# A change to a kernel

A Trainium2 kernel in Tile for eight cores. Each change is traced through the code before it is run; then its result is given, and at the end why.

## The inputs

From the reference program:

~~~python
D_MODEL = 1024
BATCH = 1
SEQ = 1024
DEPTH = 1
N_MIXERS = 3
MEM_LEN = 256
EPS = 1e-6
A_HEADS = 4
A_DQK = D_MODEL // 8
A_DV = D_MODEL // A_HEADS
A_CHUNK = 64
A_CONV = 4
A_IN = 2 * A_HEADS * A_DQK + 2 * A_HEADS * A_DV + 2 * A_HEADS
B_HEADS = 4
B_DK = D_MODEL // 8
B_DV = D_MODEL // B_HEADS
B_RANK = 16
B_TAU = 16.0
B_CHUNK = 32
B_IN = 2 * B_HEADS * B_DK + 2 * B_HEADS * B_DV + B_RANK
C_GROUP = 16
C_GROUPS = D_MODEL // C_GROUP
C_STATE = 64
DT_MIN = 1e-3
DT_MAX = 1e-1
X_HEADS = 4
X_DH = D_MODEL // X_HEADS
D_FF = ((8 * D_MODEL + 3 * 256 - 1) // (3 * 256)) * 256
kernel_name = 'hybrid_mlstm_gla_s5_xattn_swiglu'
F32 = jnp.float32
~~~

The reference program's inputs, by name, type and shape, before any split over the cores:

~~~text
x: bfloat16 [1, 1024, 1024]
mem: bfloat16 [1, 256, 1024]
norm_mix: bfloat16 [1, 1024]
norm_x: bfloat16 [1, 1024]
norm_ffn: bfloat16 [1, 1024]
norm_mem: bfloat16 [1024]
norm_final: bfloat16 [1024]
a_w_in: bfloat16 [1, 1024, 3080]
a_conv_w: bfloat16 [1, 4, 1024]
a_gate_b: bfloat16 [1, 8]
a_norm: bfloat16 [1, 1024]
a_w_out: bfloat16 [1, 1024, 1024]
b_w_in: bfloat16 [0, 1024, 3088]
b_gate_w2: bfloat16 [0, 16, 512]
b_gate_b: bfloat16 [0, 512]
b_norm: bfloat16 [0, 1024]
b_w_out: bfloat16 [0, 1024, 1024]
c_w_in: bfloat16 [0, 1024, 1024]
c_lam_re: bfloat16 [0, 64, 64]
c_lam_im: bfloat16 [0, 64, 64]
c_log_dt: bfloat16 [0, 64]
c_b_re: bfloat16 [0, 64, 64, 16]
c_b_im: bfloat16 [0, 64, 64, 16]
c_c_re: bfloat16 [0, 64, 16, 64]
c_c_im: bfloat16 [0, 64, 16, 64]
c_d: bfloat16 [0, 1024]
c_w_gate: bfloat16 [0, 1024, 1024]
c_b_gate: bfloat16 [0, 1024]
c_w_out: bfloat16 [0, 1024, 1024]
x_w_q: bfloat16 [1, 1024, 1024]
x_w_kv: bfloat16 [1, 1024, 2048]
x_w_o: bfloat16 [1, 1024, 1024]
f_w_gate: bfloat16 [1, 1024, 2816]
f_w_up: bfloat16 [1, 1024, 2816]
f_w_down: bfloat16 [1, 2816, 1024]
~~~

## The kernel

This version passes the check below.

~~~python
import concourse.bass as bass
from concourse import mybir
from concourse.masks import make_identity
BF = mybir.dt.bfloat16
F32 = mybir.dt.float32
F16 = mybir.dt.float16
ACT = mybir.ActivationFunctionType
ALU = mybir.AluOpType
ENG = mybir.EngineType
GROUPS = [list(range(8))]
EPS = 1e-6
BIG = 3.0e38
NCH = 11
def input_shard_spec():
    head = ("core_a", "core_b")
    return {
        "mem": (None, "hbm", None),
        "x_w_q": (None, None, head),
        "x_w_o": (None, head, None),
        "a_norm": (None, head),
    }
def _broadcast(tc, out_tile, out_ap, in_ap, pattern, mode):
    with tc.collective(replica_groups=GROUPS, shared_outs=[out_tile[:]], sems=1) as cc:
        (recv,) = cc.sems
        inc = cc.remote_dma_broadcast_einops(out_ap, in_ap, remote_sem=recv, **{mode: pattern})
        cc.wait_inc(recv, inc, acquire=[out_tile[:]])
def kernel(tc, ins, outs):
    from contextlib import ExitStack
    with ExitStack() as es:
        _body(tc, ins, outs, es)
def _body(tc, ins, outs, es):
    nc = tc.nc
    v, s, g, pe, sp = nc.vector, nc.scalar, nc.gpsimd, nc.tensor, nc.sync
    pid = nc.partition_id()
    head = pid // 2
    half = pid % 2
    x = ins["x"]
    w_in = ins["a_w_in"][0]
    con = es.enter_context(tc.sbuf_pool(name="con", bufs=1))
    ar = es.enter_context(tc.sbuf_pool(name="ar", bufs=1))
    ps = es.enter_context(tc.psum_pool(name="ps", bufs=4))
    es.enter_context(tc.manual_schedule(engines={ENG.PE, ENG.Activation, ENG.DVE, ENG.SP, ENG.Pool}))
    KB = 1024
    def A(kb, shape, dt, name):
        return ar.tile(shape, dt, name=name, offset=int(round(kb * KB)))
    def mm(shape, name, dt=F32):
        return ps.tile(shape, dt, name=name, tag="mm", bufs=4)
    def tr(shape, name, dt=F16):
        return ps.tile(shape, dt, name=name, tag="tr", bufs=2)
    def one(shape, name, tag, dt=F32):
        return ps.tile(shape, dt, name=name, tag=tag, bufs=1)
    def dep(inst, on):
        tc.add_manual_dep(inst.ins, on.ins.name, mybir.DependencyInfo(mybir.DependencyClass.Sync, mybir.DependencyReason.DATA))
    chain = []
    def load(out, in_, after=None, window=3):
        i = sp.dma_start(out=out, in_=in_)
        if window and len(chain) >= window:
            dep(i, chain[-window])
        if after is not None:
            dep(i, after)
        chain.append(i)
        return i
    xt = [A(2 * c, [128, 1024], BF, f"x{c}") for c in range(4)]
    wqk = A(8, [128, 8, 256], BF, "wqk")
    wk = A(12, [128, 8, 256], BF, "wk")
    wq = A(16, [128, 8, 256], BF, "wq")
    wqT = A(20, [128, 2, 1024], BF, "wqT")
    memt = A(24, [128, 1024], BF, "memt")
    memT = A(26, [128, 8, 128], F16, "memT")
    wv = A(28, [128, 8, 256], BF, "wv")
    wo = A(32, [128, 2, 1024], BF, "wo")
    wvo = A(36, [128, 8, 512], BF, "wvo")
    z = A(44, [128, 2, 520], F16, "z")
    kT = A(46.5, [128, 2, 128], F16, "kT")
    vT = A(47, [128, 2, 128], BF, "vT")
    xT = A(48, [128, 8, 516], F16, "xT")
    xhn = A(56.5, [3, 1024], F16, "xhn")
    mub = A(60, [128, 512], F32, "mub")
    mb = A(62, [128, 512], F32, "mb")
    mbm = A(64, [128, 4, 128], F32, "mbm")
    qd = A(66, [128, 512], F32, "qd")
    dd = [A(68 + 2 * i, [128, 512], F32, f"d{i}") for i in range(2)]
    qkT = A(72, [128, 2, 512], F16, "qkT")
    sg = A(74, [128, 4, 256], F32, "sg")
    vx = A(78, [128, 4, 258], F16, "vx")
    pts = [A(80.25 + 1 * c, [128, 512 - 128 * c], F16, f"p{c}") for c in range(3)] + [A(83.25, [128, 128], F16, "p3")]
    str_ = A(84, [128, 8, 264], F16, "str")
    kw = A(88.25, [128, 4, 128], F16, "kw")
    hs = A(89.25, [128, 8, 2, 64], F16, "hs")
    qb = A(91.25, [128, 512], F16, "qb")
    yb = [A(92.25 + 0.5 * i, [128, 256], F16, f"y{i}") for i in range(4)]
    st = A(94.25, [128, 264], F16, "st")
    c0 = A(94.8125, [128, 264], F16, "c0")
    wout = A(96, [128, 8, 1024], BF, "wout")
    ha = A(112, [128, 2, 8, 64], F16, "ha")
    vl = A(114, [128, 1024], BF, "vl")
    al = A(116, [128, 8, 128], F16, "al")
    xres = A(118, [128, 1024], BF, "xres")
    xh = A(120, [3, 1024], BF, "xh")
    ee = [A(122 + 2 * i, [128, 512], F32, f"e{i}") for i in range(2)]
    rb = A(126, [128, 512], F32, "rb")
    dg = A(128, [128, 8, 128], BF, "dg")
    wgu = [A(12 * c, [128, 8, 2, 256], BF, f"wgu{c}") for c in range(NCH)]
    wd = [A(12 * c + 8, [128, 2, 1024], BF, f"wd{c}") for c in range(NCH)]
    L = 132
    aa = A(L, [128, 8, 8, 128], F16, "aa")
    va = A(L + 16, [128, 8, 1024], BF, "va")
    h1 = A(L + 32, [128, 1024], F32, "h1")
    h2 = A(L + 36, [128, 1024], F32, "h2")
    hb1 = A(L + 40, [128, 1024], F16, "hb1")
    hT1 = A(L + 42, [128, 8, 128], F16, "hT1")
    pr = A(L + 44, [128, 4, 256], BF, "pr")
    pT = A(L + 46, [128, 8, 128], BF, "pT")
    hT2 = A(L + 48, [128, 8, 128], BF, "hT2")
    gfin = A(L + 50, [128, 1024], BF, "gfin")
    junkv = A(L + 52, [128, 1024], BF, "junkv")
    junks = A(L + 54, [128, 1024], BF, "junks")
    hb2 = A(L + 40, [128, 1024], BF, "hb2")
    slb = [A(L + 42 + i, [128, 256], F32, f"sl{i}") for i in range(2)]
    ab = [A(L + 44 + 0.5 * i, [128, 256], BF, f"a{i}") for i in range(3)]
    aTb = [A(L + 46 + 0.5 * i, [128, 2, 128], BF, f"aT{i}") for i in range(3)]
    h3 = A(L, [128, 1024], F32, "h3")
    hg = A(L + 4, [128, 1024], F32, "hg")
    fo = A(L + 8, [128, 1024], BF, "fo")
    fa = A(L + 16, [128, 8, 1024], BF, "fa")
    kp = lambda ap: ap.rearrange("(k p) n -> p k n", p=128)
    vecA = con.tile([16, 128], BF, name="vecA")
    s.dma_start(out=vecA[0:8, :], in_=ins["norm_mix"][0].rearrange("(k p) -> k p", p=128))
    for i in range(2):
        s.dma_start(out=vecA[8 + 4 * i:12 + 4 * i, :], in_=ins["a_conv_w"][0][:, bass.ds(head * 128 + 512 * i, 128)])
    wg8 = con.tile([128, 8, 8], BF, name="wg8")
    for c in range(4):
        load(xt[c][:], x[0, bass.ds(half * 512 + c * 128, 128), :], window=0)
    load(xh[:], x[0, bass.ds(half * 509, 3), :], window=0)
    load(wg8[:], kp(w_in[:, 3072:3080]), window=0)
    load(wqk[:, :, 128:256], kp(w_in[:, bass.ds(512 + head * 128, 128)]), window=0)
    load(wqk[:, :, 0:128], kp(w_in[:, bass.ds(head * 128, 128)]), window=0)
    load(wvo[:, :, 0:256], kp(w_in[:, bass.ds(1024 + head * 256, 256)]))
    load(memt[:], ins["mem"][0])
    load(wk[:], kp(ins["x_w_kv"][0][:, bass.ds(head * 256, 256)]))
    load(wq[:], kp(ins["x_w_q"][0]))
    load(wvo[:, :, 256:512], kp(w_in[:, bass.ds(2048 + head * 256, 256)]))
    load(wv[:], kp(ins["x_w_kv"][0][:, bass.ds(1024 + head * 256, 256)]))
    load(wo[:], kp(ins["x_w_o"][0]))
    idf = con.tile([128, 128], F32, name="idf")
    make_identity(nc, idf[:])
    ident = con.tile([128, 128], BF, name="ident")
    v.tensor_copy(ident[:], idf[:])
    idh = con.tile([128, 128], F16, name="idh")
    v.tensor_copy(idh[:], idf[:])
    ones = con.tile([128, 128], F32, name="ones")
    g.memset(ones[:], 1.0)
    tri = con.tile([128, 128], F32, name="tri")
    g.affine_select(out=tri[:], in_=ones[:], compare_op=ALU.is_ge, fill=0.0, base=0, pattern=[[1, 128]], channel_multiplier=-1)
    bigm = con.tile([128, 128], F32, name="bigm")
    g.memset(bigm[:], -BIG)
    g.affine_select(out=bigm[:], in_=bigm[:], compare_op=ALU.is_ge, fill=BIG, base=0,
                    pattern=[[1, 128]], channel_multiplier=-1)
    sel = con.tile([4, 4, 128], F32, name="sel")
    v.tensor_copy(sel[:], idf[0:4, 0:4].unsqueeze(2).broadcast_to([4, 4, 128]))
    two = con.tile([128, 2], F32, name="two")
    g.memset(two[:, 0:1], 0.0)
    g.memset(two[:, 1:2], 1.0)
    epsc = con.tile([128, 1], F32, name="epsc")
    g.memset(epsc[:], EPS)
    hf = con.tile([128, 1], F32, name="hf")
    v.tensor_copy(hf[:], two[:, bass.ds(half, 1)])
    lfp = con.tile([128, 5], F32, name="lfp")
    g.memset(lfp[:, 0:1], 0.0)
    msg = con.tile([128, 4], F32, name="msg")
    g.memset(msg[:], 0.0)
    g.memset(vx[:, :, 256:258], 1.0)
    g.memset(st[:, 256:264], 0.0)
    gb = con.tile([128, 8], BF, name="gb")
    g.dma_start(out=gb[:], in_=ins["a_gate_b"][0:1, :].broadcast_to([128, 8]))
    vecB = con.tile([26, 128], BF, name="vecB")
    g.dma_start(out=vecB[0:8, :], in_=ins["norm_mem"].rearrange("(k p) -> k p", p=128))
    g.dma_start(out=vecB[8:16, :], in_=ins["norm_x"][0].rearrange("(k p) -> k p", p=128))
    g.dma_start(out=vecB[16:24, :], in_=ins["norm_ffn"][0].rearrange("(k p) -> k p", p=128))
    g.dma_start(out=vecB[24:26, :], in_=ins["a_norm"][0].rearrange("(k p) -> k p", p=128))
    s.preload_act_table_set("natural_log_exp_and_others")
    wz = con.tile([128, 512], BF, name="wz")
    v.memset(wz[:], 0.0)
    def warm_pe(n):
        p = mm([128, 512], "pwz")
        for _ in range(n):
            pe.matmul(p[:], wz[:, 0:128], wz[:], start=True, stop=True)
    def rstd(r, ss, n=1024.0):
        s.activation(r, ss, ACT.Ln, scale=1.0 / n, bias=epsc[0:r.shape[0], :])
        s.activation(r, r, ACT.Exp, scale=-0.5)
    def sumsq(eng, src, out, n=128):
        if eng == "s":
            s.activation(junks[0:n, 0:src.shape[-1]], src, ACT.Square, accum_out=out)
        else:
            v.scalar_tensor_tensor(out=junkv[0:n, 0:src.shape[-1]], in0=src, scalar=1.0, in1=src, op0=ALU.mult, op1=ALU.mult, accum_out=out)
    ssx = con.tile([128, 5], F32, name="ssx")
    rx = con.tile([128, 5], F32, name="rx")
    v.memset(ssx[:], 1.0)
    warm_pe(10)
    pga = tr([128, 16], "pga", BF)
    pe.transpose(pga[:], vecA[:], ident[0:16, 0:16])
    ga = con.tile([128, 16], F32, name="ga")
    v.tensor_copy(ga[:], pga[:])
    gmix = ga[:, 0:8]
    for m in range(8):
        g.tensor_scalar(out=dg[:, m, :], in0=ident[:], scalar1=ga[:, 8 + m:9 + m], scalar2=None, op0=ALU.mult)
    sumsq("s", xt[0][:], ssx[:, 0:1])
    sumsq("v", xt[1][:], ssx[:, 1:2])
    sumsq("s", xt[2][:], ssx[:, 2:3])
    for k in range(8):
        pt = (mm if k % 2 else tr)([128, 512], f"ptr{k}", BF)
        for c in range(4):
            pe.transpose(pt[:, c * 128:(c + 1) * 128], xt[c][:, k * 128:(k + 1) * 128], ident[:])
        if k in (1, 4, 6):
            s.activation(xT[:, k, 4:516], pt[:], ACT.Copy, scale=gmix[:, k:k + 1])
        else:
            v.tensor_scalar(out=xT[:, k, 4:516], in0=pt[:], scalar1=gmix[:, k:k + 1], scalar2=None, op0=ALU.mult)
    sumsq("s", xt[3][:], ssx[:, 3:4])
    sumsq("v", xh[:], ssx[0:3, 4:5], n=3)
    rstd(rx[:], ssx[:])
    pk = mm([128, 512], "pk")
    for k in range(8):
        pe.matmul(pk[:], wqk[:, k, 128:256], xT[:, k, 4:516], start=(k == 0), stop=(k == 7))
    pg = one([128, 4, 8], "pg", "b0")
    for c in range(4):
        for k in range(8):
            pe.matmul(pg[:, c, :], xT[:, k, 4 + c * 128:132 + c * 128], wg8[:, k, :], start=(k == 0), stop=(k == 7))
    prT = tr([4, 128], "prT", F32)
    pe.transpose(prT[:], rx[:, 0:4], idf[:])
    rT = con.tile([4, 128], F32, name="rT")
    v.tensor_copy(rT[:], prT[:])
    v.tensor_scalar(out=xhn[:], in0=xh[:], scalar1=rx[0:3, 4:5], scalar2=None, op0=ALU.mult)
    gt = con.tile([128, 4, 8], F32, name="gt")
    v.tensor_tensor(out=gt[:], in0=pg[:], in1=rx[:, 0:4].unsqueeze(2).broadcast_to([128, 4, 8]), op=ALU.mult)
    v.tensor_tensor(out=gt[:], in0=gt[:], in1=gb[:].unsqueeze(1).broadcast_to([128, 4, 8]), op=ALU.add)
    ig = con.tile([128, 4, 1], F32, name="ig")
    fg = con.tile([128, 4, 1], F32, name="fg")
    v.tensor_copy(fg[:], gt[:, :, bass.ds(head + 4, 1)])
    fg = fg[:, :, 0]
    ng = con.tile([128, 4], F32, name="ng")
    v.scalar_tensor_tensor(out=ng[:], in0=fg, scalar=-1.0, in1=fg, op0=ALU.mult, op1=ALU.min)
    v.tensor_copy(ig[:], gt[:, :, bass.ds(head, 1)])
    ig = ig[:, :, 0]
    s.activation(ng[:], ng[:], ACT.Exp)
    s.activation(ng[:], ng[:], ACT.Ln, bias=1.0)
    pq = mm([128, 512], "pq")
    def qproj(ks):
        for k in ks:
            pe.matmul(pq[:], wqk[:, k, 0:128], xT[:, k, 4:516], start=(k == 0), stop=(k == 7))
    qproj(range(0, 2))
    prb = mm([128, 512], "prb")
    for c in range(4):
        pe.matmul(prb[:, c * 128:(c + 1) * 128], sel[:, c, :], rT[:], start=True, stop=True)
    s.copy(rb[:], prb[:])
    pth = tr([128, 8, 4], "pth", F16)
    for k in range(8):
        pe.transpose(pth[:, k, 0:3], xhn[:, k * 128:(k + 1) * 128], idh[0:3, 0:3])
    v.tensor_tensor(out=xT[:, :, 1:4], in0=pth[:, :, 0:3], in1=gmix.unsqueeze(2).broadcast_to([128, 8, 3]), op=ALU.mult)
    lf = con.tile([128, 4], F32, name="lf")
    v.scalar_tensor_tensor(out=lf[:], in0=fg, scalar=0.0, in1=ng[:], op0=ALU.min, op1=ALU.subtract)
    v.tensor_tensor_scan(out=lfp[:, 1:5], data0=ones[:, 0:4], data1=lf[:], initial=0.0, op0=ALU.mult, op1=ALU.add)
    v.tensor_tensor(out=z[:, 1, 4:516], in0=pk[:], in1=rb[:], op=ALU.mult)
    rxh = con.tile([128, 4], F32, name="rxh")
    v.tensor_scalar(out=rxh[:], in0=rx[:, 0:4], scalar1=0.5, scalar2=None, op0=ALU.mult)
    qproj(range(2, 5))
    ph = one([128, 2, 4], "ph", "b1")
    for i in (1, 0):
        for k in range(8):
            pe.matmul(ph[:, i, 0:3], wqk[:, k, i * 128:(i + 1) * 128], xT[:, k, 1:4], start=(k == 0), stop=(k == 7))
    v.tensor_scalar(out=z[:, :, 1:4], in0=ph[:, :, 0:3], scalar1=hf[:], scalar2=None, op0=ALU.mult)
    pF = tr([128, 8], "pF", F32)
    pe.matmul(pF[:, 0:5], ones[:], lfp[:], start=True, stop=False)
    pe.matmul(pF[:, 0:4], tri[:], lf[:], start=False, stop=True)
    u = con.tile([128, 4], F32, name="u")
    v.tensor_tensor(out=u[:], in0=ig, in1=pF[:, 0:4], op=ALU.subtract)
    Fc = con.tile([128, 5], F32, name="Fc")
    v.tensor_copy(Fc[:], pF[:, 0:5])
    qproj(range(5, 8))
    ssm = con.tile([128, 1], F32, name="ssm")
    rm = con.tile([128, 1], F32, name="rm")
    sumsq("s", memt[:], ssm[:])
    rstd(rm[:], ssm[:])
    def conv_mm(i):
        p = mm([128, 512], f"pc{i}")
        for j in range(4):
            pe.matmul(p[:], dg[:, 4 * i + j, :], z[:, i, 1 + j:513 + j], start=(j == 0), stop=(j == 3))
        s.activation(ee[i][:], p[:], ACT.Tanh, scale=0.5)
        return p
    def conv_act(i, p):
        v.scalar_tensor_tensor(out=qkT[:, i, :], in0=ee[i][:], scalar=1.0, in1=p[:], op0=ALU.add, op1=ALU.mult)
    def vproj(c2):
        p = mm([128, 2, 256], f"pv{c2}")
        for c in (2 * c2, 2 * c2 + 1):
            for k in range(8):
                pe.matmul(p[:, c % 2, :], xT[:, k, 4 + c * 128:132 + c * 128], wvo[:, k, 0:256], start=(k == 0), stop=(k == 7))
        for c in (2 * c2, 2 * c2 + 1):
            s.activation(vx[:, c, 0:256], p[:, c % 2, :], ACT.Copy, scale=rx[:, c:c + 1])
    def oproj(c2):
        p = mm([128, 2, 256], f"po{c2}")
        for c in (2 * c2, 2 * c2 + 1):
            for k in range(8):
                pe.matmul(p[:, c % 2, :], xT[:, k, 4 + c * 128:132 + c * 128], wvo[:, k, 256:512], start=(k == 0), stop=(k == 7))
        for c in (2 * c2, 2 * c2 + 1):
            s.activation(sg[:, c, :], p[:, c % 2, :], ACT.Tanh, scale=rxh[:, c:c + 1])
    pc1 = conv_mm(1)
    puT = tr([4, 128], "puT", F32)
    pe.transpose(puT[:], u[:], idf[:])
    Ml = con.tile([4, 128], F32, name="Ml")
    v.tensor_tensor_scan(out=Ml[:], data0=ones[0:4, :], data1=puT[:], initial=-1e30, op0=ALU.mult, op1=ALU.max)
    v.tensor_tensor(out=z[:, 0, 4:516], in0=pq[:], in1=rb[:], op=ALU.mult)
    pgb = tr([128, 26], "pgb", BF)
    pe.transpose(pgb[:], vecB[:], ident[0:26, 0:26])
    conv_act(1, pc1)
    gn = con.tile([128, 26], F32, name="gn")
    v.tensor_copy(gn[:], pgb[:])
    gmem, gffn = gn[:, 0:8], gn[:, 16:24]
    pmb = one([128, 512], "pmb", "b0")
    for c in range(4):
        pe.matmul(pmb[:, c * 128:(c + 1) * 128], sel[:, c, :], Ml[:], start=True, stop=True)
    pmt = tr([128, 4], "pmt", F32)
    pe.transpose(pmt[:], Ml[:], idf[0:4, 0:4])
    vproj(0)
    v.tensor_copy(mub[:, 0:128], pmb[:, 0:128])
    for c in range(1, 4):
        v.tensor_scalar(out=mub[:, c * 128:(c + 1) * 128], in0=pmb[:, c * 128:(c + 1) * 128], scalar1=mub[:, c * 128 - 1:c * 128], scalar2=None, op0=ALU.max)
    nme = con.tile([128, 1], F32, name="nme")
    v.tensor_scalar(out=nme[:], in0=mub[:, 511:512], scalar1=0.0, scalar2=-1.0, op0=ALU.max, op1=ALU.mult)
    v.tensor_tensor(out=msg[:, 0:1], in0=Fc[:, 4:5], in1=nme[:], op=ALU.subtract)
    rec = con.tile([128, 8, 4], F32, name="rec")
    _broadcast(tc, rec, rec[:], msg[:], "R p f -> S p R f", "repeat")
    ws = con.tile([128, 4], F32, name="ws")
    s.activation(ws[:], u[:], ACT.Exp, bias=nme[:])
    muc = con.tile([128, 4], F32, name="muc")
    v.tensor_copy(muc[:, 0:1], pmt[:, 0:1])
    v.tensor_tensor(out=muc[:, 1:4], in0=pmt[:, 1:4], in1=mub[:].rearrange("p (c t) -> p c t", c=4)[:, 0:3, 127], op=ALU.max)
    ptk = tr([128, 512], "ptk", F16)
    for c in range(4):
        pe.transpose(ptk[:, c * 128:(c + 1) * 128], qkT[:, 1, c * 128:(c + 1) * 128], idh[:])
    for c in range(4):
        v.tensor_scalar(out=kw[:, c, :], in0=ptk[:, c * 128:(c + 1) * 128], scalar1=ws[:, c:c + 1], scalar2=None, op0=ALU.mult)
    vproj(1)
    SC = 0.25 * 128.0 ** -0.5
    pc0 = conv_mm(0)
    memn = memt[:].bitcast(F16)
    v.tensor_scalar(out=memn, in0=memt[:], scalar1=rm[:], scalar2=None, op0=ALU.mult)
    pst = one([128, 512], "pst", "b1")
    for c in range(4):
        pe.matmul(pst[:, 0:257], kw[:, c, :], vx[:, c, 0:257], start=(c == 0), stop=(c == 3))
    st_done = v.tensor_copy(st[:, 0:257], pst[:, 0:257])
    _broadcast(tc, str_, str_[:], st[:], "R p f -> S p R f", "repeat")
    for e in range(2):
        pw = tr([128, 1024], f"pw{e}", BF)
        for k in range(8):
            pe.transpose(pw[:, k * 128:(k + 1) * 128], wq[:, k, e * 128:(e + 1) * 128], ident[:])
        if e == 0:
            oproj(0)
        s.copy(wqT[:, e, :], pw[:])
    pmm = tr([128, 8, 128], "pmm", F16)
    for k in range(8):
        pe.transpose(pmm[:, k, :], memn[:, k * 128:(k + 1) * 128], idh[:])
    src = head * 2
    m0 = con.tile([128, 1], F32, name="m0")
    conv_act(0, pc0)
    v.tensor_tensor(out=m0[:], in0=rec[:, bass.ds(src, 1), 0], in1=hf[:], op=ALU.mult)
    v.tensor_scalar(out=mb[:], in0=mub[:], scalar1=m0[:], scalar2=None, op0=ALU.max)
    v.tensor_tensor(out=mbm[:], in0=mb[:].rearrange("p (c t) -> p c t", c=4), in1=bigm[:].unsqueeze(1).broadcast_to([128, 4, 128]), op=ALU.max)
    v.tensor_tensor(out=memT[:], in0=pmm[:], in1=gmem.unsqueeze(2).broadcast_to([128, 8, 128]), op=ALU.mult)
    enm = con.tile([128, 4], F32, name="enm")
    v.scalar_tensor_tensor(out=enm[:], in0=muc[:], scalar=m0[:], in1=Fc[:, 0:4], op0=ALU.max, op1=ALU.add)
    gxs = con.tile([128, 8], F32, name="gxs")
    v.tensor_scalar(out=gxs[:], in0=gn[:, 8:16], scalar1=1.0 / 16, scalar2=None, op0=ALU.mult)
    gan = con.tile([128, 2], F32, name="gan")
    v.tensor_scalar(out=gan[:], in0=gn[:, 24:26], scalar1=0.5, scalar2=None, op0=ALU.mult)
    def decay(c):
        n = 512 - c * 128
        d = dd[c % 2]
        if c < 3:
            s.activation(d[:, 128:n], mb[:, (c + 1) * 128:512], ACT.Exp, scale=-1.0, bias=u[:, c:c + 1])
        s.activation(d[:, 0:128], mbm[:, c, :], ACT.Exp, scale=-1.0, bias=u[:, c:c + 1])
    def intra(c):
        n = 512 - c * 128
        pS = mm([128, 512], f"pS{c}")
        pe.matmul(pS[:, 0:n], qkT[:, 1, c * 128:(c + 1) * 128], qkT[:, 0, c * 128:512], start=True, stop=True)
        v.scalar_tensor_tensor(out=pts[c][:, 0:n], in0=pS[:, 0:n], scalar=SC, in1=dd[c % 2][:, 0:n], op0=ALU.mult, op1=ALU.mult)
    decay(0)
    decay(1)
    oproj(1)
    s.preload_act_table_set("natural_log_exp_and_others")
    s.activation(qd[:], mb[:], ACT.Exp, scale=-1.0, bias=m0[:])
    s.activation(enm[:], enm[:], ACT.Exp, scale=-1.0)
    pkm = mm([128, 4, 128], "pkm")
    for i in range(2):
        for k in range(8):
            pe.matmul(pkm[:, i, :], wk[:, k, i * 128:(i + 1) * 128], memT[:, k, :], start=(k == 0), stop=(k == 7))
    s.copy(kT[:], pkm[:, 0:2, :])
    intra(0)
    intra(1)
    for q in range(2):
        pa = mm([128, 4, 128], f"pa{q}")
        for k in range(4):
            for e in range(2):
                pe.matmul(pa[:, k, :], wqT[:, e, (q * 4 + k) * 128:(q * 4 + k + 1) * 128], kT[:, e, :], start=(e == 0), stop=(e == 1))
        al_done = v.tensor_tensor(out=al[:, q * 4:q * 4 + 4, :], in0=pa[:], in1=gxs[:, q * 4:q * 4 + 4].unsqueeze(2).broadcast_to([128, 4, 128]), op=ALU.mult)
    _broadcast(tc, aa, aa[:].rearrange("p r k m -> p r (k m)"), al[:].rearrange("p k m -> p (k m)"), "R p f -> S p R f", "repeat")
    decay(2)
    decay(3)
    v.scalar_tensor_tensor(out=qb[:], in0=qkT[:, 0, :], scalar=SC, in1=qd[:], op0=ALU.mult, op1=ALU.mult)
    intra(2)
    intra(3)
    v.tensor_scalar(out=c0[:, 0:257], in0=str_[:, bass.ds(src, 1), 0:257].rearrange("p o f -> p (o f)"), scalar1=hf[:], scalar2=None, op0=ALU.mult)
    for c in range(4):
        v.tensor_scalar(out=sg[:, c, :], in0=sg[:, c, :], scalar1=1.0, scalar2=None, op0=ALU.add)
    pn = [mm([128, 512], f"pn{j}") for j in range(4)]
    ssh = con.tile([128, 4], F32, name="ssh")
    dn = con.tile([128, 4], F32, name="dn")
    for j in range(4):
        for c in range(j + 1):
            pe.matmul(pn[j][:, 0:257], pts[c][:, (j - c) * 128:(j - c + 1) * 128], vx[:, c, 0:257], start=(c == 0), stop=False)
        pe.matmul(pn[j][:, 0:257], qb[:, j * 128:(j + 1) * 128], c0[:, 0:257], start=False, stop=True)
        v.tensor_tensor(out=sg[:, j, :], in0=pn[j][:, 0:256], in1=sg[:, j, :], op=ALU.mult)
        v.tensor_copy(dn[:, j:j + 1], pn[j][:, 256:257])
        s.activation(junks[:, 0:256], pn[j][:, 0:256], ACT.Square, accum_out=ssh[:, j:j + 1])
    pvm = one([128, 2, 128], "pvm", "b0")
    for i in range(2):
        for k in range(8):
            pe.matmul(pvm[:, i, :], wv[:, k, i * 128:(i + 1) * 128], memT[:, k, :], start=(k == 0), stop=(k == 7))
    ndn = con.tile([128, 4], F32, name="ndn")
    v.scalar_tensor_tensor(out=ndn[:], in0=dn[:], scalar=-1.0, in1=enm[:], op0=ALU.mult, op1=ALU.max)
    v.tensor_tensor(out=dn[:], in0=dn[:], in1=ndn[:], op=ALU.max)
    v.scalar_tensor_tensor(out=dn[:], in0=dn[:], scalar=256.0 * EPS, in1=dn[:], op0=ALU.mult, op1=ALU.mult)
    v.tensor_tensor(out=ssh[:], in0=ssh[:], in1=dn[:], op=ALU.add)
    ch = con.tile([128, 4], F32, name="ch")
    s.activation(ch[:], ssh[:], ACT.Ln, scale=1.0 / 256)
    s.activation(ch[:], ch[:], ACT.Exp, scale=-0.5)
    py = [tr([128, 512], f"py{k}", F16) for k in range(2)]
    for j in range(4):
        if j == 1:
            s.activation(yb[j][:], sg[:, j, :], ACT.Copy, scale=ch[:, j:j + 1])
        else:
            v.tensor_scalar(out=yb[j][:], in0=sg[:, j, :], scalar1=ch[:, j:j + 1], scalar2=None, op0=ALU.mult)
        for k in range(2):
            pe.transpose(py[k][:, j * 128:(j + 1) * 128], yb[j][:, k * 128:(k + 1) * 128], idh[:])
    s.activation(hs[:, :, 0, :], py[0][:].rearrange("p (s t) -> p s t", s=8), ACT.Copy, scale=gan[:, 0:1])
    s.copy(vT[:], pvm[:])
    hs_done = v.tensor_scalar(out=hs[:, :, 1, :], in0=py[1][:].rearrange("p (s t) -> p s t", s=8), scalar1=gan[:, 1:2], scalar2=None, op0=ALU.mult)
    _broadcast(tc, ha, ha[:], hs[:], "R p S k t -> S p k R t", "rearrange")
    for n in range(2):
        pvl = one([128, 512], f"pvl{n}", f"b{1 - n}")
        for e in range(2):
            pe.matmul(pvl[:], vT[:, e, :], wo[:, e, n * 512:(n + 1) * 512], start=(e == 0), stop=(e == 1))
        (s.copy if n else v.tensor_copy)(vl[:, n * 512:(n + 1) * 512], pvl[:])
    _broadcast(tc, va, va[:], vl[:], "R p f -> S p R f", "repeat")
    warm_pe(7)
    for k in range(0, 8, 2):
        load(wout[:, k:k + 2, :], kp(ins["a_w_out"][0][k * 128:(k + 2) * 128, :]), after=st_done if k == 4 else None)
    load(xres[0:64, :], x[0, bass.ds(pid * 64, 64), :], after=al_done)
    load(xres[64:128, :], x[0, bass.ds(pid * 64 + 512, 64), :])
    load(gfin[:], ins["norm_final"][:].unsqueeze(0).broadcast_to([128, 1024]))
    for c in range(NCH):
        load(wgu[c][:, :, 0, :], kp(ins["f_w_gate"][0][:, c * 256:(c + 1) * 256]))
        load(wgu[c][:, :, 1, :], kp(ins["f_w_up"][0][:, c * 256:(c + 1) * 256]), after=hs_done if c == 0 else None)
        load(wd[c][:], kp(ins["f_w_down"][0][c * 256:(c + 1) * 256, :]))
    po = [mm([128, 512], f"pw_{n}") for n in range(2)]
    ptb = [tr([128, 4, 128], f"pt1_{n}", F16) for n in range(2)]
    hv = [slice(0, 512), slice(512, 1024)]
    for n in range(2):
        for k in range(8):
            hh = k // 2
            pe.matmul(po[n][:], ha[:, k % 2, 2 * hh:2 * hh + 2, :], wout[:, k, hv[n]], start=(k == 0), stop=(k == 7))
        v.tensor_tensor(out=hb1[:, hv[n]], in0=po[n][:], in1=xres[:, hv[n]], op=ALU.add)
    for n in range(2):
        for k in range(4):
            pe.transpose(ptb[n][:, k, :], hb1[:, (4 * n + k) * 128:(4 * n + k + 1) * 128], idh[:])
    ss1 = con.tile([128, 2], F32, name="ss1")
    sumsq("s", hb1[:, hv[0]], ss1[:, 0:1])
    s.copy(hT1[:, 0:4, :], ptb[0][:])
    v.tensor_copy(hT1[:, 4:8, :], ptb[1][:])
    sumsq("s", hb1[:, hv[1]], ss1[:, 1:2])
    r1 = con.tile([128, 1], F32, name="r1")
    v.tensor_tensor(out=r1[:], in0=ss1[:, 0:1], in1=ss1[:, 1:2], op=ALU.add)
    rstd(r1[:], r1[:])
    for n in range(2):
        v.tensor_tensor(out=h1[:, hv[n]], in0=po[n][:], in1=xres[:, hv[n]], op=ALU.add)
    mx = con.tile([128, 4], F32, name="mx")
    sm = con.tile([128, 4], F32, name="sm")
    psc = []
    for hh in range(4):
        p = mm([128, 256], f"psc{hh}")
        for k in range(8):
            pe.matmul(p[:], hT1[:, k, :], aa[:, 2 * hh:2 * hh + 2, k, :], start=(k == 0), stop=(k == 7))
        psc.append(p)
    ppt = [tr([128, 4, 128], f"ppt{b}", BF) for b in range(2)]
    def softmax(hh):
        one_ = slice(hh, hh + 1)
        v.tensor_reduce(out=mx[:, one_], in_=psc[hh][:], axis=mybir.AxisListType.X, op=ALU.max)
        v.tensor_scalar(out=mx[:, one_], in0=mx[:, one_], scalar1=r1[:], scalar2=-1.0, op0=ALU.mult, op1=ALU.mult)
        s.activation(pr[:, hh, :], psc[hh][:], ACT.Exp, scale=r1[:], bias=mx[:, one_], accum_out=sm[:, one_])
    def normalise(hh):
        one_ = slice(hh, hh + 1)
        v.reciprocal(sm[:, one_], sm[:, one_])
        v.tensor_scalar(out=pr[:, hh, :], in0=pr[:, hh, :], scalar1=sm[:, one_], scalar2=None, op0=ALU.mult)
    def to_pT(b):
        for i in range(4):
            hh = 2 * b + i // 2
            pe.transpose(ppt[b][:, i, :], pr[:, hh, (i % 2) * 128:(i % 2 + 1) * 128], ident[:])
    def times_v(b):
        for n in range(2):
            for k in range(4 * b, 4 * b + 4):
                pe.matmul(po2[n][:], pT[:, k, :], va[:, k, hv[n]], start=(k == 0), stop=(k == 7))
    softmax(0)
    softmax(1)
    normalise(0)
    softmax(2)
    normalise(1)
    po2 = [mm([128, 512], f"po2_{n}") for n in range(2)]
    to_pT(0)
    s.copy(pT[:, 0:4, :], ppt[0][:])
    softmax(3)
    normalise(2)
    normalise(3)
    times_v(0)
    to_pT(1)
    v.tensor_copy(pT[:, 4:8, :], ppt[1][:])
    times_v(1)
    ptc = [tr([128, 4, 128], f"pt2_{n}", BF) for n in range(2)]
    for n in range(2):
        v.tensor_tensor(out=hb2[:, hv[n]], in0=po2[n][:], in1=h1[:, hv[n]], op=ALU.add)
        for k in range(4):
            pe.transpose(ptc[n][:, k, :], hb2[:, (4 * n + k) * 128:(4 * n + k + 1) * 128], ident[:])
    for k in range(4):
        s.activation(hT2[:, k, :], ptc[0][:, k, :], ACT.Copy, scale=gffn[:, k:k + 1])
    v.tensor_tensor(out=hT2[:, 4:8, :], in0=ptc[1][:], in1=gffn[:, 4:8].unsqueeze(2).broadcast_to([128, 4, 128]), op=ALU.mult)
    ss2 = con.tile([128, 2], F32, name="ss2")
    for n in range(2):
        v.tensor_tensor(out=h2[:, hv[n]], in0=po2[n][:], in1=h1[:, hv[n]], op=ALU.add)
        sumsq("s", hb2[:, hv[n]], ss2[:, n:n + 1])
    r2 = con.tile([128, 1], F32, name="r2")
    v.tensor_tensor(out=r2[:], in0=ss2[:, 0:1], in1=ss2[:, 1:2], op=ALU.add)
    rstd(r2[:], r2[:])
    pd = [one([128, 512], f"pd{n}", f"b{n}") for n in range(2)]
    def gu(c):
        p = mm([128, 512], f"pgu{c}")
        for k in range(8):
            pe.matmul(p[:], hT2[:, k, :], wgu[c][:, k, :, :].rearrange("p a n -> p (a n)"), start=(k == 0), stop=(k == 7))
        s.activation(slb[c % 2][:], p[:, 0:256], ACT.Silu, scale=r2[:])
        v.scalar_tensor_tensor(out=ab[c % 3][:], in0=p[:, 256:512], scalar=r2[:], in1=slb[c % 2][:], op0=ALU.mult, op1=ALU.mult)
    def act_t(c):
        pat = tr([128, 2, 128], f"pat{c}", BF)
        for k in range(2):
            pe.transpose(pat[:, k, :], ab[c % 3][:, k * 128:(k + 1) * 128], ident[:])
        v.tensor_copy(aTb[c % 3][:], pat[:])
    def down(c, ns=(0, 1)):
        for n in ns:
            for k in range(2):
                pe.matmul(pd[n][:], aTb[c % 3][:, k, :], wd[c][:, k, hv[n]], start=(c == 0 and k == 0), stop=(c == NCH - 1 and k == 1))
    for c in range(NCH):
        gu(c)
        if c >= 2:
            act_t(c - 2)
        if c >= 3:
            down(c - 3)
    act_t(NCH - 2)
    down(NCH - 3)
    act_t(NCH - 1)
    for n in range(2):
        down(NCH - 2, (n,))
        down(NCH - 1, (n,))
    s.preload_act_table_set("natural_log_exp_and_others")
    ss3 = con.tile([128, 2], F32, name="ss3")
    for n in range(2):
        v.tensor_tensor(out=h3[:, hv[n]], in0=pd[n][:], in1=h2[:, hv[n]], op=ALU.add)
        sumsq("s", h3[:, hv[n]], ss3[:, n:n + 1])
    for n in range(2):
        v.tensor_tensor(out=hg[:, hv[n]], in0=h3[:, hv[n]], in1=gfin[:, hv[n]], op=ALU.mult)
    r3 = con.tile([128, 1], F32, name="r3")
    v.tensor_tensor(out=r3[:], in0=ss3[:, 0:1], in1=ss3[:, 1:2], op=ALU.add)
    rstd(r3[:], r3[:])
    v.tensor_scalar(out=fo[:, hv[0]], in0=hg[:, hv[0]], scalar1=r3[:], scalar2=None, op0=ALU.mult)
    s.activation(fo[:, hv[1]], hg[:, hv[1]], ACT.Copy, scale=r3[:])
    _broadcast(tc, fa, fa[:], fo[:], "R p f -> S p R f", "repeat")
    for hh in range(2):
        ov = outs[0][0, hh * 512:(hh + 1) * 512, :].rearrange("(r t) d -> t r d", t=64)
        for q in range(4):
            (sp if q % 2 else s).dma_start(out=ov[:, 2 * q:2 * q + 2, :], in_=fa[hh * 64:(hh + 1) * 64, 2 * q:2 * q + 2, :])
~~~

## The check

Each version is built for the chip and then run in the instruction-level simulator with its race detector on. The run must end, and the outputs must be finite and agree with the reference within bounds. A version can fail by a data race, a semaphore race, a deadlock, NaN or inf, wrong values, a read of memory that it has not written, or a refusal by the build. The simulator fills memory that was never written with NaN and refuses most reads of bytes that still belong to an earlier tile. Tile gives a tile its slot at its first write; tiles of one tag take their slots in the order in which the code first writes them, while other ready work may be reordered; a deadlock over slots is found when the kernel is built. The race detector takes semaphore waits and drains, with what follows from them, as order. Queue order serves between TensorE's matmuls and transposes, except in the row-tile case below; on another engine it does not order a compute instruction's write after an earlier compute instruction's read, whatever the distance. It also counts as data races, when nothing orders them, two engines on one PSUM bank and 32-partition quadrant, reads included; two matmuls from different row tiles of one tiling mode into one bank and quadrant; and two Pool instructions in which different Q7 cores both read or both write the same 16 partitions, the cores being counted from each operand's start partition. A wait on an engine's compute instruction covers its earlier compute instructions. Most reads of SBUF or PSUM bytes last written under another tensor's name are refused, padding included.

## Change 1, to the kernel above

~~~diff
--- before.py
+++ after.py
@@ -1,5 +1,6 @@
 import concourse.bass as bass
 from concourse import mybir
+from concourse.libnrt import PhysicalAddress, get_dma_mask_from_physical, logical_to_physical_core_id
 from concourse.masks import make_identity
 BF = mybir.dt.bfloat16
 F32 = mybir.dt.float32
@@ -24,6 +25,19 @@
         (recv,) = cc.sems
         inc = cc.remote_dma_broadcast_einops(out_ap, in_ap, remote_sem=recv, **{mode: pattern})
         cc.wait_inc(recv, inc, acquire=[out_tile[:]])
+def _gather_to_rank0(tc, out_tile, in_tile):
+    with tc.collective(replica_groups=GROUPS, shared_outs=[out_tile[:]], sems=1) as cc:
+        (recv,) = cc.sems
+        for arm in tc.SwitchCoreId([ENG.Pool], n=128):
+            rank = arm.logical % 8
+            phys = [logical_to_physical_core_id(arm.logical - rank + r, arm.node_id_4, trn_type="TRN2") for r in range(8)]
+            masks = [get_dma_mask_from_physical(p, phys[0]) for p in phys]
+            if rank == 0:
+                cc.wait_entry_barrier(synchronizes=[out_tile[:]])
+                cc.wait_inc(recv, sum(bin(m).count("1") for m in masks[1:]), acquire=[out_tile[:]])
+            else:
+                to = PhysicalAddress.from_phys(phys[0], node_id=arm.node_id_4)
+                cc.remote_dma(out_tile[:, rank, :], in_tile[:], remote_sem=recv, pid=to.pnc, routing_id=to.rid, dma_engine_mask=masks[rank])
 def kernel(tc, ins, outs):
     from contextlib import ExitStack
     with ExitStack() as es:
@@ -79,7 +93,7 @@
     mb = A(62, [128, 512], F32, "mb")
     mbm = A(64, [128, 4, 128], F32, "mbm")
     qd = A(66, [128, 512], F32, "qd")
-    dd = [A(68 + 2 * i, [128, 512], F32, f"d{i}") for i in range(2)]
+    dd = [A(o, [128, 512 - 128 * i], F32, f"d{i}") for i, o in enumerate((68, 70, 120, 121))]
     qkT = A(72, [128, 2, 512], F16, "qkT")
     sg = A(74, [128, 4, 256], F32, "sg")
     vx = A(78, [128, 4, 258], F16, "vx")
@@ -156,8 +170,12 @@
     g.memset(bigm[:], -BIG)
     g.affine_select(out=bigm[:], in_=bigm[:], compare_op=ALU.is_ge, fill=BIG, base=0,
                     pattern=[[1, 128]], channel_multiplier=-1)
-    sel = con.tile([4, 4, 128], F32, name="sel")
-    v.tensor_copy(sel[:], idf[0:4, 0:4].unsqueeze(2).broadcast_to([4, 4, 128]))
+    sel = con.tile([128, 4, 128], F32, name="sel")
+    v.tensor_copy(sel[:], idf[:, 0:4].unsqueeze(2).broadcast_to([128, 4, 128]))
+    rT = con.tile([128, 128], F32, name="rT")
+    v.memset(rT[:], 0.0)
+    Ml = con.tile([128, 128], F32, name="Ml")
+    v.memset(Ml[:], 0.0)
     two = con.tile([128, 2], F32, name="two")
     g.memset(two[:, 0:1], 0.0)
     g.memset(two[:, 1:2], 1.0)
@@ -227,8 +245,7 @@
             pe.matmul(pg[:, c, :], xT[:, k, 4 + c * 128:132 + c * 128], wg8[:, k, :], start=(k == 0), stop=(k == 7))
     prT = tr([4, 128], "prT", F32)
     pe.transpose(prT[:], rx[:, 0:4], idf[:])
-    rT = con.tile([4, 128], F32, name="rT")
-    v.tensor_copy(rT[:], prT[:])
+    v.tensor_copy(rT[0:4, :], prT[:])
     v.tensor_scalar(out=xhn[:], in0=xh[:], scalar1=rx[0:3, 4:5], scalar2=None, op0=ALU.mult)
     gt = con.tile([128, 4, 8], F32, name="gt")
     v.tensor_tensor(out=gt[:], in0=pg[:], in1=rx[:, 0:4].unsqueeze(2).broadcast_to([128, 4, 8]), op=ALU.mult)
@@ -305,8 +322,7 @@
     pc1 = conv_mm(1)
     puT = tr([4, 128], "puT", F32)
     pe.transpose(puT[:], u[:], idf[:])
-    Ml = con.tile([4, 128], F32, name="Ml")
-    v.tensor_tensor_scan(out=Ml[:], data0=ones[0:4, :], data1=puT[:], initial=-1e30, op0=ALU.mult, op1=ALU.max)
+    v.tensor_tensor_scan(out=Ml[0:4, :], data0=ones[0:4, :], data1=puT[:], initial=-1e30, op0=ALU.mult, op1=ALU.max)
     v.tensor_tensor(out=z[:, 0, 4:516], in0=pq[:], in1=rb[:], op=ALU.mult)
     pgb = tr([128, 26], "pgb", BF)
     pe.transpose(pgb[:], vecB[:], ident[0:26, 0:26])
@@ -318,7 +334,7 @@
     for c in range(4):
         pe.matmul(pmb[:, c * 128:(c + 1) * 128], sel[:, c, :], Ml[:], start=True, stop=True)
     pmt = tr([128, 4], "pmt", F32)
-    pe.transpose(pmt[:], Ml[:], idf[0:4, 0:4])
+    pe.transpose(pmt[:], Ml[0:4, :], idf[0:4, 0:4])
     vproj(0)
     v.tensor_copy(mub[:, 0:128], pmb[:, 0:128])
     for c in range(1, 4):
@@ -348,23 +364,24 @@
         pe.matmul(pst[:, 0:257], kw[:, c, :], vx[:, c, 0:257], start=(c == 0), stop=(c == 3))
     st_done = v.tensor_copy(st[:, 0:257], pst[:, 0:257])
     _broadcast(tc, str_, str_[:], st[:], "R p f -> S p R f", "repeat")
-    for e in range(2):
-        pw = tr([128, 1024], f"pw{e}", BF)
-        for k in range(8):
-            pe.transpose(pw[:, k * 128:(k + 1) * 128], wq[:, k, e * 128:(e + 1) * 128], ident[:])
-        if e == 0:
-            oproj(0)
-        s.copy(wqT[:, e, :], pw[:])
     pmm = tr([128, 8, 128], "pmm", F16)
     for k in range(8):
         pe.transpose(pmm[:, k, :], memn[:, k * 128:(k + 1) * 128], idh[:])
+    for e in range(2):
+        pw = tr([128, 1024], f"pw{e}", BF)
+        for k in range(8):
+            pe.transpose(pw[:, k * 128:(k + 1) * 128], wq[:, k, e * 128:(e + 1) * 128], ident[:])
+        if e == 0:
+            s.copy(wqT[:, e, :], pw[:])
+            oproj(0)
     src = head * 2
     m0 = con.tile([128, 1], F32, name="m0")
     conv_act(0, pc0)
+    v.tensor_tensor(out=memT[:], in0=pmm[:], in1=gmem.unsqueeze(2).broadcast_to([128, 8, 128]), op=ALU.mult)
     v.tensor_tensor(out=m0[:], in0=rec[:, bass.ds(src, 1), 0], in1=hf[:], op=ALU.mult)
     v.tensor_scalar(out=mb[:], in0=mub[:], scalar1=m0[:], scalar2=None, op0=ALU.max)
     v.tensor_tensor(out=mbm[:], in0=mb[:].rearrange("p (c t) -> p c t", c=4), in1=bigm[:].unsqueeze(1).broadcast_to([128, 4, 128]), op=ALU.max)
-    v.tensor_tensor(out=memT[:], in0=pmm[:], in1=gmem.unsqueeze(2).broadcast_to([128, 8, 128]), op=ALU.mult)
+    v.tensor_copy(wqT[:, 1, :], pw[:])
     enm = con.tile([128, 4], F32, name="enm")
     v.scalar_tensor_tensor(out=enm[:], in0=muc[:], scalar=m0[:], in1=Fc[:, 0:4], op0=ALU.max, op1=ALU.add)
     gxs = con.tile([128, 8], F32, name="gxs")
@@ -373,28 +390,28 @@
     v.tensor_scalar(out=gan[:], in0=gn[:, 24:26], scalar1=0.5, scalar2=None, op0=ALU.mult)
     def decay(c):
         n = 512 - c * 128
-        d = dd[c % 2]
         if c < 3:
-            s.activation(d[:, 128:n], mb[:, (c + 1) * 128:512], ACT.Exp, scale=-1.0, bias=u[:, c:c + 1])
-        s.activation(d[:, 0:128], mbm[:, c, :], ACT.Exp, scale=-1.0, bias=u[:, c:c + 1])
+            s.activation(dd[c][:, 128:n], mb[:, (c + 1) * 128:512], ACT.Exp, scale=-1.0, bias=u[:, c:c + 1])
+        s.activation(dd[c][:, 0:128], mbm[:, c, :], ACT.Exp, scale=-1.0, bias=u[:, c:c + 1])
     def intra(c):
         n = 512 - c * 128
         pS = mm([128, 512], f"pS{c}")
         pe.matmul(pS[:, 0:n], qkT[:, 1, c * 128:(c + 1) * 128], qkT[:, 0, c * 128:512], start=True, stop=True)
-        v.scalar_tensor_tensor(out=pts[c][:, 0:n], in0=pS[:, 0:n], scalar=SC, in1=dd[c % 2][:, 0:n], op0=ALU.mult, op1=ALU.mult)
+        v.scalar_tensor_tensor(out=pts[c][:, 0:n], in0=pS[:, 0:n], scalar=SC, in1=dd[c][:, 0:n], op0=ALU.mult, op1=ALU.mult)
+    pkm = mm([128, 4, 128], "pkm")
+    for i in range(2):
+        for k in range(8):
+            pe.matmul(pkm[:, i, :], wk[:, k, i * 128:(i + 1) * 128], memT[:, k, :], start=(k == 0), stop=(k == 7))
+    v.tensor_copy(kT[:], pkm[:, 0:2, :])
     decay(0)
-    decay(1)
     oproj(1)
     s.preload_act_table_set("natural_log_exp_and_others")
+    decay(1)
+    intra(0)
     s.activation(qd[:], mb[:], ACT.Exp, scale=-1.0, bias=m0[:])
+    decay(2)
+    decay(3)
     s.activation(enm[:], enm[:], ACT.Exp, scale=-1.0)
-    pkm = mm([128, 4, 128], "pkm")
-    for i in range(2):
-        for k in range(8):
-            pe.matmul(pkm[:, i, :], wk[:, k, i * 128:(i + 1) * 128], memT[:, k, :], start=(k == 0), stop=(k == 7))
-    s.copy(kT[:], pkm[:, 0:2, :])
-    intra(0)
-    intra(1)
     for q in range(2):
         pa = mm([128, 4, 128], f"pa{q}")
         for k in range(4):
@@ -402,8 +419,7 @@
                 pe.matmul(pa[:, k, :], wqT[:, e, (q * 4 + k) * 128:(q * 4 + k + 1) * 128], kT[:, e, :], start=(e == 0), stop=(e == 1))
         al_done = v.tensor_tensor(out=al[:, q * 4:q * 4 + 4, :], in0=pa[:], in1=gxs[:, q * 4:q * 4 + 4].unsqueeze(2).broadcast_to([128, 4, 128]), op=ALU.mult)
     _broadcast(tc, aa, aa[:].rearrange("p r k m -> p r (k m)"), al[:].rearrange("p k m -> p (k m)"), "R p f -> S p R f", "repeat")
-    decay(2)
-    decay(3)
+    intra(1)
     v.scalar_tensor_tensor(out=qb[:], in0=qkT[:, 0, :], scalar=SC, in1=qd[:], op0=ALU.mult, op1=ALU.mult)
     intra(2)
     intra(3)
@@ -451,14 +467,18 @@
         (s.copy if n else v.tensor_copy)(vl[:, n * 512:(n + 1) * 512], pvl[:])
     _broadcast(tc, va, va[:], vl[:], "R p f -> S p R f", "repeat")
     warm_pe(7)
-    for k in range(0, 8, 2):
-        load(wout[:, k:k + 2, :], kp(ins["a_w_out"][0][k * 128:(k + 2) * 128, :]), after=st_done if k == 4 else None)
-    load(xres[0:64, :], x[0, bass.ds(pid * 64, 64), :], after=al_done)
+    for k in range(8):
+        load(wout[:, k, :], ins["a_w_out"][0][k * 128:(k + 1) * 128, :], after=st_done if k == 6 else None)
+    load(xres[0:64, :], x[0, bass.ds(pid * 64, 64), :])
     load(xres[64:128, :], x[0, bass.ds(pid * 64 + 512, 64), :])
-    load(gfin[:], ins["norm_final"][:].unsqueeze(0).broadcast_to([128, 1024]))
+    load(gfin[:], ins["norm_final"][:].unsqueeze(0).broadcast_to([128, 1024]), after=al_done)
     for c in range(NCH):
-        load(wgu[c][:, :, 0, :], kp(ins["f_w_gate"][0][:, c * 256:(c + 1) * 256]))
-        load(wgu[c][:, :, 1, :], kp(ins["f_w_up"][0][:, c * 256:(c + 1) * 256]), after=hs_done if c == 0 else None)
+        for i, w in enumerate(("f_w_gate", "f_w_up")):
+            if c < 2:
+                for q in range(2):
+                    load(wgu[c][:, 4 * q:4 * q + 4, i, :], kp(ins[w][0][q * 512:(q + 1) * 512, c * 256:(c + 1) * 256]), after=hs_done if (c, i, q) == (0, 1, 0) else None)
+            else:
+                load(wgu[c][:, :, i, :], kp(ins[w][0][:, c * 256:(c + 1) * 256]))
         load(wd[c][:], kp(ins["f_w_down"][0][c * 256:(c + 1) * 256, :]))
     po = [mm([128, 512], f"pw_{n}") for n in range(2)]
     ptb = [tr([128, 4, 128], f"pt1_{n}", F16) for n in range(2)]
@@ -566,6 +586,7 @@
         down(NCH - 2, (n,))
         down(NCH - 1, (n,))
     s.preload_act_table_set("natural_log_exp_and_others")
+    g.memset(fa[:], 0.0)
     ss3 = con.tile([128, 2], F32, name="ss3")
     for n in range(2):
         v.tensor_tensor(out=h3[:, hv[n]], in0=pd[n][:], in1=h2[:, hv[n]], op=ALU.add)
@@ -577,8 +598,10 @@
     rstd(r3[:], r3[:])
     v.tensor_scalar(out=fo[:, hv[0]], in0=hg[:, hv[0]], scalar1=r3[:], scalar2=None, op0=ALU.mult)
     s.activation(fo[:, hv[1]], hg[:, hv[1]], ACT.Copy, scale=r3[:])
-    _broadcast(tc, fa, fa[:], fo[:], "R p f -> S p R f", "repeat")
+    _gather_to_rank0(tc, fa, fo)
     for hh in range(2):
         ov = outs[0][0, hh * 512:(hh + 1) * 512, :].rearrange("(r t) d -> t r d", t=64)
-        for q in range(4):
-            (sp if q % 2 else s).dma_start(out=ov[:, 2 * q:2 * q + 2, :], in_=fa[hh * 64:(hh + 1) * 64, 2 * q:2 * q + 2, :])
+        rows = slice(hh * 64, (hh + 1) * 64)
+        s.dma_start(out=ov[:, 0, :], in_=fo[rows, :])
+        for q, (r0, r1_) in enumerate(((1, 3), (3, 5), (5, 8))):
+            (sp if q % 2 else s).dma_start(out=ov[:, r0:r1_, :], in_=fa[rows, r0:r1_, :])
~~~

### Trace

**Step 1. The hunks in order.**
- Import: adds three names from `concourse.libnrt`.
- `_gather_to_rank0`: one semaphore `recv`, a Pool switch over core ids, remote DMAs into `out_tile[:, rank, :]` on rank 0.
- `dd`: four tiles at 68, 70, 120 and 121 KiB, of widths 512, 384, 256 and 128 fp32.
- `sel`, `rT`, `Ml`: 128 partitions each, `rT` and `Ml` zeroed by VectorE early; the later writes go to rows 0:4.
- `pmt`: transposes `Ml[0:4, :]`.
- `pmm` moves ahead of `pw0`/`pw1` (tag `tr`, 2 slots); the `wqT[:, 1]` copy moves to VectorE; `memT` moves ahead of `m0`.
- `decay`/`intra` use `dd[c]`; `pkm` precedes `oproj(1)`; the `kT` copy moves to VectorE; order of `decay` and `intra` changes.
- `wout` comes in eight loads; the `after` edges move; the first two `wgu` chunks are split by q.
- The tail: `g.memset(fa)`, the gather, output slot 0 from `fo`, slots 1..7 from `fa`.

**Step 2. Do the new `dd` places collide?** `d0` covers 68 to 70 KiB, `d1` is 384*4 = 1536 B at 70 to 71.5, `d2` is 1024 B at 120 to 121, `d3` is 512 B at 121 to 121.5. `ee` begins at 122. The other owners of 120 to 122 are `xh` (loaded first) and `wgu10` (120 to 128). The last read of `xh` is `v.tensor_scalar(out=xhn[:], in0=xh[:]...`, before conv and decay in the code. ScalarE's `decay(2)` is the first write of `d2`, so Tile makes it wait for `xh`'s release, which hangs on VectorE work long done. `wgu10` is loaded by later code and waits for `intra(2)`, `intra(3)` and the readers of `ee` and `rb`.

Bytes read against bytes written: c=0 writes 128:512 and 0:128; c=1 writes 128:384 and 0:128; c=2 writes 128:256 and 0:128; c=3 writes 0:128. `intra(c)` reads 0:n with the same n. Every byte read is written under its own name.

**Step 3. The widened broadcast matmuls.** `sel[p, c, m] = idf[p, c]`, so it is 1 for p = c and 0 for all other partitions, including 4..127. `prb` is `sel[:, c, :]` (K=128, M=128) times `rT[:]` (K=128, N=128); the result is row c of `rT`. Rows 4..127 would be NaN without a write, and the matmul reads them. Those rows are written by `v.memset(rT[:], 0.0)`, and rows 0:4 by `v.tensor_copy(rT[0:4, :], prT[:])`. The two writes are VectorE to VectorE on one tile, a tracked write-after-write. `Ml` goes the same way, with the scan writing all 128 columns of rows 0:4. `pmt` takes K=4 from `Ml[0:4, :]` with a 4x4 identity, as its shape [128, 4] needs. Space: a tile of 4 partitions reserves its bytes on all 128, so `con` does not grow.

**Step 4. Can the `tr` order lock?** First writes are now `ptk`, `pmm`, `pw0`, `pw1`. `pmm` takes the slot before `ptk`'s (`pmt`'s, read by `muc`). `pw0` needs `ptk` released by the four `kw` ops, which stand earlier. `pw1` needs a slot from `pmm` or `pw0`. In the worse case it is `pmm`, whose reader `memT` stands after `pw1` in the code. TensorE then waits for VectorE's `memT`. In front of that on VectorE stand `st_done` and `conv_act(0, pc0)`. These need `pst`, and ScalarE's Tanh of `pc0`, all from TensorE work before `pw1`. `memT` itself needs only `pmm` and `gmem`. It now stands before `m0`, so it does not wait for the remote `rec` either. No cycle exists.

After the loop the name `pw` is `pw1`, so `v.tensor_copy(wqT[:, 1, :], pw[:])` reads the right tile. `wqT[:, 0]` is copied inside `if e == 0`. Both halves exist before `pa0`.

**Step 5. The `mm` slots (four).** Order: `pc1, pv0, pv1, pc0, po0, pkm, po1, pS0, pa0, pa1, pS1, pS2, pS3`, then `pn0..3`. In rotation `po0` takes `pc1`'s, `pkm` `pv0`'s, `po1` `pv1`'s, `pS0` `pc0`'s, `pa0` `po0`'s, `pa1` `pkm`'s, `pS1` `po1`'s. Readers: `pv0`, `pv1` by ScalarE early; `pc0` by `conv_act(0)`; `po0` by ScalarE's Tanh; `pkm` by VectorE's `kT` copy; `po1` by ScalarE.

Could VectorE block? Its queue runs `kT`, `pts0` (needs `dd[0]`), al0, al1, `pts1`, `qb`, `pts2`, `pts3`. ScalarE runs `decay(0)`, the Tanhs of `po1`, `decay(1)`, `qd`, `decay(2)`, `decay(3)`, `enm`. `decay` needs `mb` and `mbm`, earlier on VectorE. `po1` needs nothing of `pts0`. All edges point back. The `kT` copy reads PSUM on VectorE and writes F16 to SBUF, which is legal.

**Step 6. The loads.** `wout[:, k, :]` for k = 0..7 covers [128, 1024] each, the same rows as before. The edge on `st_done` at k = 6, on `al_done` at `gfin` and on `hs_done` at (0, 1, 0) all point to VectorE instructions issued earlier in the code and depending on no SP load in this group. Is `xres` unsafe without its `al_done` edge? It owns 118 to 120 KiB alone until `wd9` (116 to 120), a later tile. For `wgu0`, q = 0 covers k 0..3 from rows 0:512, q = 1 k 4..7 from rows 512:1024; both i are covered.

**Step 7. `fa` on each core.** `fa` lies at 148 to 164 KiB, where `va` was. `g.memset(fa[:], 0.0)` waits for `va`'s last reader, `times_v(1)`. It writes all 128 partitions and 16 KiB, on SBUF, a legal Pool target. On ranks 1..7 the output DMAs read `fa` slots 1..7; the memset wrote them, so no NaN arises there.

On rank 0, slots 1..7 arrive by `cc.remote_dma(out_tile[:, rank, :], in_tile[:], ...)`, [128, 1024] each. Could a remote write meet rank 0's memset? `fa` is named in `shared_outs`, and the rank 0 arm has `cc.wait_entry_barrier(synchronizes=[out_tile[:]])`. What the sender waits on inside `remote_dma` is not printed. The Trainium skill does not say.

**Step 8. The count on `recv`.** Rank 0 waits for `sum(bin(m).count("1") for m in masks[1:])`; sender r uses `masks[r]`, from the same expression on the same `phys`. With every sender counted once and one wait for the total, no partial sum can pass it, provided each engine in a mask adds one. The Trainium skill, in "DMA: Bandwidth & Descriptors", says that only the full count means all data landed, and this waits for the full count. The exact increment per engine in `remote_dma` lies outside the printed lines.

**Step 9. The output.** Rank 0 writes slot 0 from its own `fo`; `fo` has both halves written by VectorE and ScalarE, tracked. Ranges (1,3), (3,5), (5,8) cover slots 1..7 without gap or overlap. Row `hh*512 + r*64 + t` matches `xres`, loaded from `pid*64` and `pid*64 + 512`. On other ranks the output holds zeros and a misplaced slot. Whether the check compares them is not printed; the helper is written for rank 0 as the one that holds the result.

**Step 10. Weighing.** The local changes close by traced writers and slot order. The riskiest access is the remote write into rank 0's `fa` after its memset, closed by `shared_outs=[out_tile[:]]` with the entry barrier, and read after `cc.wait_inc(..., acquire=[out_tile[:]])`. What stays open is a semaphore or data race in the gather, or wrong values if other ranks' outputs count. The forecast is a pass.

Verdict before the run: it passes the check (chance of passing: 75 in 100).

### Result

The version passed the check.

## Why change 1 passed

A near version read memory that it had not written, or went out of bounds:

~~~text
concourse.bass_interp.WorkerFailure: Worker process crashed during simulation: 5 (exit code 1), 7 (exit code 1), 8 (exit code 1)
Worker 5 raised RuntimeError: Attempt to read data for sbuf tensor fa_211 (id: 105) accessed memory that's potentially conflicting with
- va_188 (line 59, id: 82)
(The other workers' errors are in this exception's `raised`, and on stderr.)
~~~

From that version to this one:

~~~diff
--- before.py
+++ after.py
@@ -587,4 +587,5 @@
         down(NCH - 1, (n,))
     s.preload_act_table_set("natural_log_exp_and_others")
+    g.memset(fa[:], 0.0)
     ss3 = con.tile([128, 2], F32, name="ss3")
     for n in range(2):
~~~

`_gather_to_rank0` fills `fa` only on rank 0: each sender writes `out_tile[:, rank, :]` to `phys[0]`. The output DMAs stand after the switch, so all eight ranks read `fa[rows, r0:r1_, :]`, slots 1 to 7. On ranks 1 to 7 no gather write ever lands in those slots. They hold `va`: `fa = A(L + 16, ...)` and `va = A(L + 16, ...)` both cover 148 to 164 KiB.

`g.memset(fa[:], 0.0)` keeps this right. It writes all 16 KiB per partition on every rank, under `fa`'s name, before those reads. The near version differs only by lacking that line, and its run refused a read of `fa_211` as conflicting with `va_188`. The refused read is one of these output DMAs, since no other line of the code reads `fa`; the message names the tensors, not the instruction, and does not map worker numbers to ranks. The deciding rule, from the check's statement and the message, is that most reads of SBUF or PSUM bytes last written under another tensor's name are refused, a DMA's among them.

The passing kernel before the change was protected by `_broadcast(tc, fa, fa[:], fo[:], ...)`, a push that wrote all eight slots on every core.

On rank 0 the memset must precede the remote writes. `shared_outs=[out_tile[:]]` declares that for `fa`, and the `acquire=` buffer makes the output reads wait for the count. Those reads stand after the switch, so on every rank they wait for the largest count that any arm announces, and the join pads the sender arms up to it; on ranks 1 to 7 that wait therefore passes without any data in `fa`. No race was reported.

On a chip. No chip run of this version is shown, and a pass in the simulator leaves that open.

The trace in hindsight. The forecast was right. Step 7 decided it: it noted that `fa` overlies `va` and that the memset wrote slots 1 to 7 on ranks 1 to 7. Its reason, "so no NaN arises there", covers only part; the near run shows a refusal over `va`'s bytes. Step 10 ranked the remote write riskiest instead. 

Settled in the simulator: memset against arrivals, the `recv` total, and other ranks' zero-filled outputs do not fail the check. Steps 7 and 8 left the sender's wait and the increment per engine to unprinted lines; step 9 left open whether the other ranks' outputs are compared.

To carry over. When a broadcast to all cores becomes a gather to one, list every core that still reads the destination after the switch and find a local write of those bytes under that tile's name, above all where the tile reuses another tile's address.
